# A change to a kernel

A Trainium2 kernel in raw Bass. Each change is traced through the code before it is run; then its result is given, and at the end why.

## The inputs

From the reference program:

~~~python
D_MODEL = 1024
BATCH = 1
SEQ = 256
DEPTH = 1
HEAD_DIM = 64
DIL_GROUPS = ((128, 1), (512, 4), (2048, 16))
A_HEADS_PER_GROUP = 4
A_HEADS = A_HEADS_PER_GROUP * len(DIL_GROUPS)
A_OUT = A_HEADS_PER_GROUP * HEAD_DIM
B_HEADS = 4
B_V_DIM = 2 * HEAD_DIM
B_OUT = B_HEADS * B_V_DIM
C_HEADS = 4
C_OUT = C_HEADS * HEAD_DIM
IDX_HEADS = 8
IDX_DIM = 64
TOPK_MAX = 256
D_FF = 2816
NUM_BUCKETS = 32
MAX_DISTANCE = 2048
BIAS_HEADS = A_HEADS + B_HEADS + C_HEADS
Q_BLOCK = 128
RMS_EPS = 1e-6
A_QKV_COLS = 3 * A_HEADS * HEAD_DIM
B_QK_COLS = 4 * B_HEADS * HEAD_DIM
B_V_COLS = B_HEADS * B_V_DIM
C_COLS = C_HEADS * HEAD_DIM + 2 * HEAD_DIM
IDX_COLS = IDX_HEADS * IDX_DIM + IDX_DIM + IDX_HEADS
GATE_COLS = 3 * D_MODEL
N_IN = A_QKV_COLS + B_QK_COLS + B_V_COLS + C_COLS + IDX_COLS + GATE_COLS
DEPTH_2 = 2
MEM_LEN = 256
MLA_HEADS = 8
MLA_NOPE = 64
MLA_ROPE = 32
MLA_V = 64
MLA_Q_RANK = 384
MLA_KV_RANK = 256
ROPE_BASE = 10000.0
NSA_HEADS = 8
NSA_KV_HEADS = 2
NSA_DH = 64
def setup_inputs(seed=0):
    out = dict(first_inputs(seed))
    for name, value in second_inputs(seed + 1).items():
        if name != "x":
            out[name + "_2"] = value
    return out
def setup_inputs(seed=0):
    import zlib
    import numpy as np
    out = dict(_drawn_inputs(seed))
    spreads = {}
    factors = {'diff_lambda': 6.145,
     'ffn2_norm': 3.001,
     'ln_in_g_2': 2.715,
     'ln_mem_g_2': 8.0,
     'ln_mem_b_2': 5.563,
     'mla_cq_g_2': 8.0,
     'mla_ckv_g_2': 8.0,
     'nsa_pe_k_2': 8.0,
     'nsa_w1_k_2': 3.304,
     'nsa_b1_k_2': 8.0,
     'nsa_w2_k_2': 3.446,
     'nsa_pe_v_2': 8.0,
     'nsa_b1_v_2': 8.0,
     'ffn_conv_b_2': 6.474}
    for name, (base, spread) in spreads.items():
        noise = np.random.default_rng([zlib.crc32(name.encode()), seed]).standard_normal(out[name].shape)
        drawn = base * np.exp(spread * noise) if base else spread * noise
        out[name] = __import__('jax').numpy.asarray(drawn.astype(out[name].dtype))
    for name, factor in factors.items():
        out[name] = (out[name] * factor).astype(out[name].dtype)
    return out
~~~

## The kernel

This version passes the check below. Parts that the changes do not touch are left out, as marked.

~~~python
import math
from contextlib import ExitStack
import numpy as np
import concourse.bass as bass
from concourse import mybir
F32 = mybir.dt.float32
ALU = mybir.AluOpType
ACT = mybir.ActivationFunctionType
AX = mybir.AxisListType
P = 128
T = 256
TT = T // P
D = 1024
KD = D // P
# ... lines 15 to 25 left out
LAYERS = 2
# ... lines 27 to 31 left out
C_IQ, C_IK, C_IW = 4224, 4736, 4800
# ... lines 33 to 36 left out
N_LIN = 1976
# ... lines 38 to 40 left out
W_DUP, W_SEL, W_END = 30096, 30608, 31120
# ... lines 42 to 50 left out
UPS, DOWNS = 11, len(DOWN)
FIRST_PANELS = [1] + [2] * (UPS - 1) + [1] * DOWNS + [1] * 16 + [1] * 3 + [1] * 2 + [2] * UPS + [1] * DOWNS
LAYER_PANELS = [1] * 4 + [1] * 2 + [2, 1, 2, 1] + [1] + [1] * 2 + [1] + [1] * 2 + [1] * 2 + [2] * UPS + [1] * DOWNS
N_FIRST, N_LAYER = len(FIRST_PANELS), len(LAYER_PANELS)
EVERY_PANEL = FIRST_PANELS + LAYER_PANELS * LAYERS
(P_UP1, P_DN1, P_WIN, P_BRA, P_OUT1, P_UP2, P_DN2) = (0, 11, 17, 33, 36, 38, 49)
(L_WIN, L_UQ, L_UKV, L_OUT, L_WQ, L_WO, L_UP, L_DN) = (N_FIRST + x for x in (0, 4, 5, 11, 14, 16, 18, 29))
L_CMP, L_WK, L_WV = ([N_FIRST + x for x in pair] for pair in ((6, 8), (7, 9), (10, 13)))
(G_UP1, G_WIN, G_UP2) = (0, 11, 27)
G_LAYER = 26
(H_WIN, H_UQ, H_UKV, H_WK, H_WV, H_WQ, H_UP) = (38 + x for x in (0, 4, 6, 8, 10, 13, 15))
(B_N1, B_H1, B_N2, B_IDX, B_A, B_B, B_C, B_O, B_Y, B_N3, B_H2, B_MEM) = (0, 4, 25, 29, 32, 38, 42, 44, 48, 52, 56, 67)
B_LAYER = 39
(E_X, E_CQ, E_CW, E_NSA, E_MLA, E_O, E_X1, E_OX, E_X2) = (71 + x for x in (0, 4, 8, 10, 15, 23, 27, 31, 35))
# ... lines 65 to 74 left out
def turn_bank(b):
    if B_H1 <= b < B_N2 or B_IDX <= b < B_O or B_H2 <= b < E_X:
# ... lines 77 to 79 left out
    for b0 in (B_N1, B_N2, B_N3):
        if b0 <= b < b0 + 4:
            return (4, 3, 4, 3)[b - b0]
    if b >= E_X:
        for b0, banks in ((E_X, (4, 3, 4, 3)), (E_X1, (4, 6, 4, 3)), (E_X2, (4, 3, 4, 3))):
            if b0 <= (b - E_X) % B_LAYER + E_X < b0 + 4:
                return banks[(b - E_X) % B_LAYER + E_X - b0]
# ... lines 87 to 93 stand in the diff
F_GATE = F_WIN + WINS
F_OUT1 = F_GATE + GATES
F_UP2 = F_OUT1 + 2
F_DN2 = F_UP2 + UPS
F_LWIN = F_DN2 + DOWNS
F_LOUT = F_LWIN + LWINS
F_LQ = F_LOUT + 2
F_LWO = F_LQ + LQS
F_LUP = F_LWO + 2
F_DN = F_LUP + UPS
F_LAYER = LWINS + 2 + LQS + 2 + UPS + DOWNS
C_UP1, C_WIN, C_SIDE, C_UP2, C_LWIN = 0, UPS, UPS + WINS, UPS + WINS + GATES, 2 * UPS + WINS + GATES
C_LQ, C_LUP, C_LAYER = C_LWIN + LWINS, C_LWIN + LWINS + LQS, LWINS + LQS + UPS
A_UP1, A_WIN, A_OUT1, A_UP2, A_LWIN, A_LOUT, A_LQ, A_LWO, A_LUP, A_LAYER = 0, 2, 4, 6, 8, 10, 12, 14, 16, 10
OUT_FORMS = [F_OUT1] + [f + F_LAYER * l for l in range(LAYERS) for f in (F_LOUT, F_LWO)]
OF_OUTS = [f + d for f in OUT_FORMS for d in range(2)]
def fourths(f):
    return f + 1 - sum(x <= f for x in OF_OUTS)
FOURTH_ON_VECTOR = [F_UP1, F_UP1 + 1, F_UP2, F_UP2 + 1] + [f + F_LAYER * l for l in range(LAYERS) for f in [F_LQ + j for j in range(LQS)] + [F_LUP + j for j in range(UPS)]]
APART = (F_WIN, F_LWIN, F_LWIN + F_LAYER)
FORM_PANELS = list(range(P_UP1, P_WIN + WINS)) + [P_WIN + 10 + q for q in range(GATES)] + [P_OUT1, P_OUT1 + 1] + list(range(P_UP2, P_UP2 + UPS + DOWNS)) + \
    [n + N_LAYER * l for l in range(LAYERS) for n in [L_WIN + j for j in range(LWINS)] + [L_OUT, L_OUT + 1] + [L_WQ + j for j in range(LQS)] + [L_WO, L_WO + 1] + [L_UP + j for j in range(UPS)] + [L_DN + d for d in range(DOWNS)]]
LAYER_NORMS = (10, 11, 12, 13, 15, 16, 17, 18, 19, 20)
# ... lines 117 to 122 stand in the diff
    half = BUCKETS // 2
    large = half + (np.log(nf / np.float32(half)) / np.float32(math.log(2048 / half))
                    * np.float32(BUCKETS - half)).astype(np.int32)
    return np.where(n < half, n, np.minimum(large, BUCKETS - 1))
def constants():
    p = np.arange(P)
    ident = np.eye(P, dtype=np.float32)
    flip = ident[::-1].copy()
# ... lines 131 to 157 left out
def at(value, per, l):
    return value if l is None else value + per * l
def unit(kind, n, tile):
    keys = T if kind == "X" else 2 * NC if kind == "K" else P * (tile + 1)
    subs = 3 if kind == "A" else 4 if kind == "K" else 2
    return dict(kind=kind, n=n, tile=tile, keys=keys, subs=subs, pitch=512 if kind == "C" else keys, nk=1 if kind == "K" else keys // P,
# ... lines 164 to 178 left out
def two_blocks_kernel(nc, a, out):
    ctx = ExitStack()
    with ctx:
# ... lines 182 to 186 left out
        XT = sb("x_t", [P, KD, T])
        ring = sb("ring", [P, RING, SLOT])
        W = sb("work", [P, W_END])
# ... lines 190 to 230 left out
        HT = w(W_HT, KF, T)
        Y = w(W_Y, TT, D)
        HS = [w(W_HS + 1408 * k, KF // 2, P) for k in range(3)]
        XS = [w(W_O1 + 512 * k, KD // 2, P) for k in range(4)]
        slots = w(W_L, 2, 5, 256)
        TEMPS = W_L + 1024
# ... lines 237 to 259 left out
        P2 = w(0, TT, N_LIN)
# ... lines 261 to 297 left out
        group_free = sem("group_free")
# ... lines 299 to 306 left out
        first_done, first_out = sem("first_done"), sem("first_out")
# ... lines 308 to 349 left out
            return PS[:, (g % 2) * 1024:(g % 2) * 1024 + 1024]
        def bank(b):
            return ALL[:, 512 * b:512 * b + 512]
        def corners(j):
            x, y, z = [bank(b) for b in ((0, 1, 2) if j % 2 == 0 else (6, 7, 3))]
            return {1: bank(5)[:, (j % 2) * 256:(j % 2) * 256 + 256], 2: x[:, 0:256], 6: x[:, 256:512],
                    7: y[:, 0:256], 5: y[:, 256:512], 4: z[:, 0:256], 3: z[:, 256:512]}
# ... lines 357 to 365 stand in the diff
        def quarters(n, chunks, pitch):
            v = ring[:, n % RING, 0:chunks * pitch].rearrange("p (i q c) -> p i q c", q=2, c=pitch)
            h = pitch // 2
            return v[:, :, 0, 0:h], v[:, :, 0, h:pitch], v[:, :, 1, 0:h], v[:, :, 1, h:pitch]
        def sums_of_weights(f, chunks, pitch):
            if F_GATE <= f < F_GATE + GATES:
                q = f - F_GATE
# ... lines 373 to 376 left out
                return [v[:, 0], v[:, 1], quarters(FORM_PANELS[f], chunks, pitch)[2]]
            if f in OF_OUTS:
# ... lines 379 to 386 left out
                return [t2, t3, quarters(FORM_PANELS[f], chunks, pitch)[2]]
            if f in APART:
                return [w(o, chunks // 2, pitch // 2) for o in (W_MEM, W_MEM + 1024, W_L)]
            return [w(W_FORMS + 3072 * (f % 2) + 1024 * t, chunks // 2, pitch // 2) for t in range(3)]
        def moving(f, n, chunks, pitch):
            b11, t1, b21, b22 = quarters(n, chunks, pitch)
            t2, t3, t4 = sums_of_weights(f, chunks, pitch)
            return {1: b11, 2: b21, 3: b22, 4: t4, 5: t1, 6: t2, 7: t3}
# ... lines 395 to 400 left out
        def branch_bank(j, i, h):
            return bank({"a": (0, 1, 2, 3), "c": (6, 7, 0, 1), "b": (2, 3, 6, 7)}[j][2 * h + i])
        def totals(l):
            order = (5, 6, 7, 3, 0, 1, 2) if l is None else (5, 6, 7, 3, 4, 1, 0)
            return {p: bank(b) for p, b in zip(STREAM, order)}
        def share_bank(p):
            return bank({1: 0, 2: 1, 6: 2, 5: 3, 3: 6, 7: 7, 4: 1}[p])
        block = ctx.enter_context(nc.Block())
        @block.sync
        def _(sp):
# ... lines 411 to 418 left out
            sp.dma_start(GB[:, 0, :], bass.AP(gain.tensor, gain.offset, [[0, P], [1, D]])).then_inc(first_norm_in, 16)
# ... lines 420 to 423 left out
            def load(n, parts):
                free(n)
                for dst, src in parts:
                    sp.dma_start(dst, src).then_inc(w_loaded[n % RING], 16)
            def slot(n, k, cols, at_col=0, width=None):
                v = ring[:, n % RING, 0:k * cols].rearrange("p (k c) -> p k c", k=k)
                return v[:, :, at_col:at_col + (width or cols)]
            def rows(src, k0, k):
                return src[k0 * P:(k0 + k) * P, :].rearrange("(k p) c -> p k c", p=P)
            def up(n0, wg, wu):
                for j in range(UPS):
                    n, c = n0 + j, 256 * j
                    gate, up_part = (slot(n, KD, 512, 0, 256), wg(c)), (slot(n, KD, 512, 256, 256), wu(c))
                    if n == 0:
                        sp.dma_start(*gate).then_inc(first_gate_in, 16)
                        x_tile(1)
                        load(n, [up_part])
                        bias_inputs()
                    else:
                        load(n, [gate, up_part])
            def cols(name):
                v = a[name][0].rearrange("(k p) c -> p k c", p=P)
                return lambda c: v[:, :, bass.ds(c, 256)]
            def down(n0, name):
                k0 = 0
                for j, k in enumerate(DOWN):
                    load(n0 + j, [(slot(n0 + j, k, D), rows(a[name][0], k0, k))])
# ... lines 451 to 454 left out
            for j in range(8):
                n = P_WIN + j
                load(n, [(slot(n, KD, 512), win[:, :, 512 * j:512 * j + 512])])
            load(P_WIN + 8, [(slot(P_WIN + 8, KD, 512), win[:, :, 4096:4608])])
            load(P_WIN + 9, [(slot(P_WIN + 9, KD, 512, 0, 200), win[:, :, 4608:4808])])
            for j in range(6):
# ... lines 461 to 463 left out
                load(n, [(slot(n, KD, 512), win[:, :, C_GATE + 512 * GATE_ORDER[j]:C_GATE + 512 * GATE_ORDER[j] + 512])])
            sp.wait_ge(panel_done, P_WIN + 15)
            for j, (name, k) in enumerate((("w_branch_a", 2), ("w_branch_c", 2), ("w_branch_b", 4))):
                load(P_BRA + j, [(slot(P_BRA + j, k, D), rows(a[name][0], 0, k))])
            for j in range(2):
                load(P_OUT1 + j, [(slot(P_OUT1 + j, 4, D), rows(a["w_out"][0], 4 * j, 4))])
            up(P_UP2, cols("ffn2_w_gate"), cols("ffn2_w_up"))
            down(P_DN2, "ffn2_w_down")
            def lay(name, l, k0, k, per):
                return a[name].rearrange("l (k p) c -> p (l k) c", p=P)[:, bass.ds(per * l + k0, k), :]
            for l in range(LAYERS):
# ... lines 475 to 481 stand in the diff
                    load(n, [(slot(n, KD, 512), lay("xa_wkv_2", l, 0, KD, KD)[:, :, c:c + 512])])
                for j, name in enumerate(("nsa_w1_k_2", "nsa_w1_v_2")):
                    n = q + L_CMP[j]
                    dst, src = slot(n, 16, P), lay(name, l, 0, 16, 16)
                    load(n, [(dst[0:HD], src[0:HD]), (dst[HD:P], src[HD:P])])
                    memory_columns(q + L_WK[j], 512 * j)
                memory_columns(q + L_WV[0], 1024)
                for j in range(2):
                    load(q + L_OUT + j, [(slot(q + L_OUT + j, 4, D), lay("w_out_2", l, 4 * j, 4, 8))])
                memory_columns(q + L_WV[1], 1536)
                for j in range(2):
                    n = q + L_WQ + j
                    load(n, [(slot(n, KD, 512), lay("xa_wq_2", l, 0, KD, KD)[:, :, 512 * j:512 * j + 512])])
                for j in range(2):
                    load(q + L_WO + j, [(slot(q + L_WO + j, 4, D), lay("xa_wo_2", l, 4 * j, 4, 8))])
                def lcols(c0):
                    v = a["ffn_w_up_2"].rearrange("l (k p) c -> p (l k) c", p=P)
                    return lambda c: v[:, bass.ds(KD * l, KD), bass.ds(c + c0, 256)]
                up(q + L_UP, lcols(DFF), lcols(0))
                k0 = 0
                for j, k in enumerate(DOWN):
                    load(q + L_DN + j, [(slot(q + L_DN + j, k, D), lay("ffn_w_down_2", l, k0, k, KF))])
                    k0 += k
            for i in range(TT):
                sp.wait_ge(rows_ready, 13 + i + PER_Y * LAYERS)
                sp.dma_start(out[0, i * P:(i + 1) * P, :], X[:, i, :]).then_inc(done, 16)
            sp.wait_ge(done, 16 * TT)
        @block.gpsimd
        def _(pool):
            def every(src):
                return bass.AP(src.tensor, src.offset, [[0, P], [1, src.shape[0]]])
            def fourth_sums(fs):
                for f in fs:
# ... lines 515 to 521 stand in the diff
                    pool.wait_ge(forms_ready, f + 1)
                    if F_GATE <= f < F_GATE + GATES:
                        pool.wait_ge(part_done, 2 * (C_SIDE + f - F_GATE) + 1)
                    t2, _, t4 = sums_of_weights(f, chunks, pitch)
                    nc.gpsimd.tensor_tensor(t4, quarters(n, chunks, pitch)[2], t2, ALU.subtract).then_inc(fourth_ready, 1)
            def row(name, n, l):
                return bass.AP(a[name].tensor, 0, [[0, P], [1, n * LAYERS]])[:, bass.ds(l * n, n)]
            def parameters(l):
                cw = a["ffn_conv_w_2"].rearrange("l t (c p) -> (l t) c p", p=P)
                cb = a["ffn_conv_b_2"].rearrange("l (c p) -> l c p", p=P)
                for t in range(3):
                    pool.dma_start(W[44 * (t % 2):44 * (t % 2) + 44, V_CW + P * (t // 2):V_CW + P * (t // 2) + P],
                                   cw[bass.ds(3 * l + t, 1), :, :].rearrange("o c p -> (o c) p")).then_inc(p_in, 16)
                pool.dma_start(W[44:88, V_CW + P:V_CW + 2 * P],
                               cb[bass.ds(l, 1), :, :].rearrange("o c p -> (o c) p")).then_inc(p_in, 16)
                pool.dma_start(CG[:, 0:384], row("mla_cq_g_2", 384, l)).then_inc(p_in, 16)
                pool.dma_start(CG[:, 384:640], row("mla_ckv_g_2", 256, l)).then_inc(p_in, 16)
                for j, s in enumerate("kv"):
                    pool.dma_start(small[:, 64 - 64 * j:128 - 64 * j],
                                   a[f"nsa_w2_{s}_2"].rearrange("l p c -> (l p) c")[bass.ds(P * l, P), :]).then_inc(p_in, 16)
                    pool.dma_start(b1[:, j:j + 1],
                                   a[f"nsa_b1_{s}_2"].rearrange("l (p o) -> (l p) o", o=1)[bass.ds(P * l, P), :]).then_inc(p_in, 16)
                    with nc.allow_non_contiguous_dma("32 position rows of 64, turned"):
                        pool.dma_start(pe_t[:, j, :], a[f"nsa_pe_{s}_2"].rearrange(
                            "l (t o) e -> (o e) (l t)", o=2)[:, bass.ds(16 * l, 16)]).then_inc(p_in, 16)
            pool.wait_ge(bias_vec, 1)
            pool.dma_start(shared[:, 0:384], bass.AP(a["qk_gain"].tensor, 0, [[0, P], [1, 384]])).then_inc(s_in, 16)
            pool.dma_start(shared[:, 384:640], bass.AP(a["diff_lambda"].tensor, 0, [[0, P], [1, 256]])).then_inc(s_in, 16)
            pool.dma_start(bo_gain, bass.AP(a["diff_out_norm"].tensor, 0, [[0, P], [1, P]])).then_inc(s_in, 16)
            pool.dma_start(bias_rows, bvec[0:BIAS_HEADS, :]).then_inc(d_out, 16)
            pool.wait_ge(d_out, 16)
            pool.dma_start(raw_bias, bass.AP(bias_rows.tensor, 0, [[1, P], [384, BIAS_HEADS], [1, T]])).then_inc(h_in, 16)
# ... lines 554 to 593 left out
            for l in range(LAYERS):
                fourth_sums(range(F_LWIN + F_LAYER * l, F_LOUT + F_LAYER * l))
                pool.wait_ge(panel_done, L_WIN + N_LAYER * l + LWINS)
# ... lines 597 to 600 left out
                nc.gpsimd.memset(W[MQ:P, V_QTM:V_QTM + 16 * T], 0.0).then_inc(pads_zero, 1)
                pool.drain()
                pool.wait_ge(comp_in, at(1, 1, l))
                nc.gpsimd.memset(W[:, V_KTN:V_KTN + 3 * T], 0.0).then_inc(pads_zero, 1)
                pool.wait_ge(rows_ready, at(14, PER_Y, l))
                for k, (g, b) in enumerate((("ln1_g_2", "ln1_b_2"), ("ln2_g_2", "ln2_b_2"), ("ln3_g_2", "ln3_b_2"))):
                    if k:
                        pool.wait_ge(rows_ready, at(18 + 4 * k, PER_Y, l))
                    pool.dma_start(GB[:, 0, :], row(g, D, l)).then_inc(g_in, 16)
                    pool.dma_start(GB[:, 1, :], row(b, D, l)).then_inc(g_in, 16)
# ... lines 611 to 615 left out
        def _(pe):
            mm = nc.tensor.matmul
# ... lines 618 to 620 left out
            def group(g, l=None):
                g = at(g, G_LAYER, l)
                if g >= 2:
                    pe.wait_ge(group_free, g - 1)
# ... lines 625 to 638 left out
            def shared_product(n0, f0, a0, b_turned, turn_tile, l=None):
                n0 = at(n0, N_LAYER, l)
                k = OUT_FORMS.index(f0)
                acts = stationary(XT, XS[0:3], 0)
# ... lines 643 to 673 left out
            def expand(n0, f0, g0, c0, h0, a0, b_turned, turn_first_tile, turn_second_tile, h_batch, flip):
                acts = stationary(XT, XS[0:3], 0)
# ... lines 676 to 682 left out
                def head(j):
# ... lines 684 to 688 left out
                    if c0 + j:
                        pe.wait_ge(first_out, c0 + j)
# ... lines 691 to 695 left out
                def tail(j):
                    arrived(n0 + j)
# ... lines 698 to 736 left out
                product(1, 2)
                pe.wait_ge(fourth_ready, fourths(f0))
                half_turned(b_turned, 2, l)
                half_turned(b_turned, 3, l)
                product(0, 4)
            def project(n0, count, f0, g0, c0, a0, b_turned, turn_tile, l=None):
# ... lines 743 to 751 stand in the diff
                    group(g0 + j)
                    pe.wait_ge(first_out, c0 + j)
                def head(j):
                    banks_free(j)
                    product(j, 1).then_inc(first_done, 1)
                    product(j, 2)
# ... lines 758 to 773 left out
                for j in range(2, count):
                    head(j)
                    tail(j)
                pe.wait_ge(first_out, c0 + count)
            def last_columns(n, g, width, into, l=None):
                n, g = at(n, N_LAYER, l), at(g, G_LAYER, l)
                arrived(n)
                pe.wait_ge(group_free, g - 1)
                for i in range(TT):
                    for k in range(KD):
                        last = mm(into(i)[:, 0:width], XT[:, k, i * P:(i + 1) * P],
                                  ring[:, n % RING, k * 512:k * 512 + width], start=(k == 0), stop=(k == KD - 1))
                last.then_inc(panel_done, 1)
            def expand_turned(n0, count, f0, g0, c0, a0, b_turned, turn_tile, l):
                n0, g0 = at(n0, N_LAYER, l), at(g0, G_LAYER, l)
                acts = stationary(XT, XS[0:3], 0)
                steps = [(c, i) for c in range(2) for i in range(KD // 2)]
                def product(j, p, some=steps):
                    weights = moving(f0 + j, n0 + j, KD, 512)[p]
                    for c, i in some:
                        last = mm(corners(j)[p][:, c * P:(c + 1) * P], weights[:, i, c * P:(c + 1) * P], acts[p][:, i, :],
                                  start=(i == 0), stop=(i == KD // 2 - 1))
                    return last
                def banks_free(j):
                    arrived(n0 + j)
                    group(g0 + j)
                    pe.wait_ge(first_out, c0 + j)
# ... lines 801 to 823 left out
                pe.wait_ge(first_out, c0 + count)
            def contract(n0, f0, g_last, h0, l=None, turn_hidden=None, between={}):
                n0 = at(n0, N_LAYER, l)
                g_last = at(g_last, G_LAYER, l)
                acts, sums = stationary(HT, HS, 1), totals(l)
# ... lines 829 to 836 left out
                for d in range(DOWNS - 2):
                    arrived(n0 + d)
                    pe.wait_ge(hidden_sums, h0 + ends[d])
                    for p in STREAM:
                        if p == 6:
                            pe.wait_ge(forms_ready, f0 + d + 1)
                        if d == 0 and p == 1:
                            pe.wait_ge(group_free, g_last)
                        if d == 0 and p == (3 if l is not None else 7):
                            pe.wait_ge(group_free, g_last + 1)
# ... lines 847 to 873 left out
            def batch(b, blocks, l=None):
# ... lines 875 to 878 left out
                for x in blocks:
                    rows_in, width = x.shape[0], x.shape[1]
# ... lines 881 to 883 left out
            def half_turned(b0, c, l=None):
                pe.wait_ge(turned_out, at(b0 + c + 1, B_LAYER, l))
# ... lines 886 to 933 left out
            def attend(units, u0, l=None, between={}):
# ... lines 935 to 960 left out
                def value(j):
# ... lines 962 to 969 left out
                    for n, (s, kb) in enumerate(blocks):
                        pt = PTS[:, u % 2, n * P:(n + 1) * P]
                        first = n == 0 if k == "A" else kb == 0
# ... lines 973 to 987 left out
            def flip_biases(c):
# ... lines 989 to 993 left out
                mm(bank(turn_bank(b)), flip, raw_bias[:, 2 * c:2 * c + 2, :], start=True, stop=True).then_inc(turned, 1)
# ... lines 995 to 998 left out
            def turn_and_biases():
                turn_tile(B_N1, 1, 1, 1)
                pe.wait_ge(c_in, 48)
                mm(bank(7)[0:BIAS_HEADS, 0:384], relb, onehot, start=True, stop=True).then_inc(bias_mm, 1)
# ... lines 1003 to 1014 left out
            def gate_panel(q, relus, between):
# ... lines 1016 to 1019 left out
                pe.wait_ge(first_out, C_SIDE + q)
# ... lines 1021 to 1039 left out
            def late_gate_piece(piece):
                def between():
                    n, i, k0 = P_WIN + 15, piece // 4, 2 * (piece % 4)
                    if piece == 1:
                        pe.wait_ge(group_free, G_WIN + 15)
# ... lines 1045 to 1052 left out
            def late_gate_out():
                pe.wait_ge(group_free, G_WIN + 16)
# ... lines 1055 to 1057 left out
            def index_scores(u, q):
                def scores():
                    pe.wait_ge(turned_out, B_IDX + 3)
                    pe.wait_ge(group_free, G_WIN + 10 + q)
# ... lines 1062 to 1072 left out
            def turn_index(c):
                def turn():
                    if c == 0:
                        pe.wait_ge(heads_ready, 3)
                    chunks = [P1[:, :, C_IQ + j * P:C_IQ + (j + 1) * P] for j in (2 * c, 2 * c + 1)] if c < 2 else [dup[:, 0, :, :]]
# ... lines 1078 to 1096 left out
            pe.wait_ge(group_free, G_WIN + 14)
            pe.wait_ge(first_out, C_SIDE + GATES)
# ... lines 1099 to 1147 left out
            for l in range(LAYERS):
                def turn_tile_of(b0, src, ready, half, l):
                    def turn(i, h):
                        turn_rows(b0, src, ready, l, half, [i], [h])
                    return turn
                def turn_mixed(b0, units, ready, l):
                    def turn(i):
                        if i == 0:
                            pe.wait_ge(unit_done, at(units, U2, l))
                            turn_rows(b0, O1, None, l, None, [0])
                        else:
# ... lines 1159 to 1165 stand in the diff
                batch(E_CQ + 3, [P2[:, i, D_CKV + j * P:D_CKV + (j + 1) * P] for j in range(2) for i in range(TT)], l)
                pe.wait_ge(p_in, at(PARAMS, PARAMS, l))
                for j in range(2):
                    batch(E_CW + j, [CW[0:88, j, :]], l)
                def turn_columns(b, columns):
                    batch(E_NSA + b, [P2[:, i, c:c + HD] for c in columns for i in range(TT)], l)
                pe.wait_ge(group_free, at(H_WIN + 3, G_LAYER, l))
                for j in range(2):
                    batch(E_NSA + j, [P2[:, i, D_NQ + m * P:D_NQ + (m + 1) * P] for m in (2 * j, 2 * j + 1) for i in range(TT)], l)
# ... lines 1175 to 1179 left out
                pe.wait_ge(group_free, at(H_WIN + 4, G_LAYER, l))
                batch(E_NSA + 4, [P2[:, i, c:c + P] for c in (D_KS, D_KW) for i in range(TT)], l)
                def memory_keys(j, blocks):
# ... lines 1183 to 1186 left out
                    for c in blocks:
                        for k in range(KD):
                            last = mm(o[:, c * T:(c + 1) * T], ring[:, n % RING, k * 512 + c * P:k * 512 + (c + 1) * P],
# ... lines 1190 to 1192 left out
                def compressed(j):
                    n = at(L_CMP[j], N_LAYER, l)
                    arrived(n)
                    for t in range(16):
                        last = mm(bank(6 + j)[:, 0:30], ring[:, n % RING, t * P:(t + 1) * P],
# ... lines 1198 to 1230 left out
                def values_between(i, half):
                    def between():
                        if (i, half) == (0, 0):
                            pe.wait_ge(group_free, at(H_WK + 2, G_LAYER, l))
                        memory_values(0, (i,), (1, 3), range(4 * half, 4 * half + 4))
                    return between
                pe.wait_ge(group_free, at(H_WK + 1, G_LAYER, l))
# ... lines 1238 to 1242 left out
                pe.wait_ge(group_free, at(H_WV + 2, G_LAYER, l))
# ... lines 1244 to 1247 left out
                def turn_over_values(i, h):
                    if (i, h) == (1, 0):
                        pe.wait_ge(group_free, at(H_WV + 3, G_LAYER, l))
                    turn_x1(i, h)
                expand_turned(L_WQ, LQS, F_LQ + F_LAYER * l, H_WQ, C_LQ + C_LAYER * l, A_LQ + A_LAYER * l, E_X1, turn_over_values, l)
                pe.wait_ge(group_free, at(H_WQ + 2, G_LAYER, l))
                attend(UNITS_X, U1 + len(UNITS_2), l)
                shared_product(L_WO, F_LWO + F_LAYER * l, A_LWO + A_LAYER * l, E_OX, turn_mixed(E_OX, U1 + len(UNITS_2) + 2, 23, l), l)
                expand_turned(L_UP, UPS, F_LUP + F_LAYER * l, H_UP, C_LUP + C_LAYER * l, A_LUP + A_LAYER * l, E_X2, turn_tile_of(E_X2, X, 25, 13, l), l)
                contract(L_DN, F_DN + F_LAYER * l, H_UP + 10, UPS * (2 + l), l)
        @block.scalar
        def _(act):
            copy, activation = nc.scalar.copy, nc.scalar.activation
            def rstd(k, n, l=None):
                act.wait_ge(var_ready, at(k + 1, PER_RSTD, l))
                if k in LAYER_NORMS:
                    activation(RS[:, 0:1], AG[:, 1:2], ACT.Ln, bias=eps_ln)
                else:
                    activation(RS[:, 0:n], VR[:, 0:n], ACT.Ln)
                act.drain()
                activation(RS[:, 0:n], RS[:, 0:n], ACT.Exp, scale=-0.5).then_inc(rstd_ready, 1)
            def rstd_tiles(k, l=None):
                for i in range(TT):
                    rstd(k + i, 1, l)
            def batch_out(b, dst, parts=P, l=None, scale=1.0):
# ... lines 1273 to 1275 left out
                src = bank(turn_bank(b))[0:parts, 0:n]
# ... lines 1277 to 1279 left out
            def turned_rows(b0, dst, l=None, batches=range(4)):
                for c in batches:
                    i, h = c // 2, c % 2
                    batch_out(b0 + c, dst[:, 4 * h:4 * h + 4, i * P:(i + 1) * P], P, l)
            def last_columns(n, g, dst, width, source, l=None):
                act.wait_ge(panel_done, at(n + 1, N_LAYER, l))
                act.wait_ge(group_free, at(g, G_LAYER, l))
                for i in range(TT):
                    last = copy(dst(i), source(i)[:, 0:width])
                last.then_inc(group_free, 1)
            def rstd_and_turn(k, b0, l_norm=None, l=None):
# ... lines 1291 to 1300 stand in the diff
                first(0)
                turned_rows(b0, XT, l, range(2, 4))
                for j in range(1, count):
                    first(j)
                    if j in between:
                        between[j]()
            def first_copies(g0, c0, turn_second_tile, h_batch, flip):
                def first(j):
                    act.wait_ge(first_done, c0 + j + 1)
                    copy(slots[:, j % 2, 4, :], corners(j)[1]).then_inc(first_out, 1)
                def silu(j):
                    act.wait_ge(group_free, g0 + j + 1)
# ... lines 1313 to 1316 left out
                first(0)
                turn_second_tile()
                first(1)
                for j in range(1, UPS):
                    if j > 1:
                        first(j)
# ... lines 1323 to 1328 left out
            def attend(units, u0, l=None, between={}):
# ... lines 1330 to 1344 left out
                def out_of_psum(j):
# ... lines 1346 to 1351 left out
                    copy(PTS[:, u % 2, 0:n], PT[:, o:o + n]).then_inc(probs_out, 1)
                n = len(units)
                for j in range(n + 2):
                    if j in between:
                        between[j]()
# ... lines 1357 to 1360 left out
            def evacuate(n, j, g, dst, width, l=None):
# ... lines 1362 to 1366 left out
                for i in range(TT):
                    last = copy(dst(i), o[:, i * 512:i * 512 + width])
                last.then_inc(group_free, 1)
            logs_and_exps = "natural_log_exp_and_others"
            nc.scalar.preload_act_table_set(logs_and_exps)
            def flipped(c):
                if c is not None:
                    batch_out(flip_batch(c), TB[:, 2 * c:2 * c + 2, :])
            rstd(0, 1)
            turned_rows(B_N1, XT, None, range(2))
# ... lines 1377 to 1383 stand in the diff
                t = TEMPS + 1024 * ((q + 1) % 2)
                copy(W[:, t:t + 256], corners(q + 1)[1]).then_inc(first_out, 1)
            def gate(q):
                act.wait_ge(group_free, G_WIN + 11 + q)
                activation(gates[q], gates[q], ACT.Sigmoid)
            def late_gate_out():
                act.wait_ge(panel_done, P_WIN + 16)
                for i in range(TT):
                    last = copy(gates[5][:, i, :], bank(1 + 2 * i))
                last.then_inc(group_free, 1)
# ... lines 1394 to 1400 left out
            def batch_out_keys(b, pairs):
                act.wait_ge(turned, b + 1)
                o, c = bank(turn_bank(b)), 0
# ... lines 1404 to 1408 left out
            rstd(6, 10)
# ... lines 1410 to 1416 left out
            def heads_of_b(c):
                if c == 0:
                    batch_out(B_B, P1[:, 0, 768:1280])
                elif c == 1:
                    act.wait_ge(turned, B_B + 2)
                    activation(qb(2), bank(turn_bank(B_B + 1))[:, 0:T], ACT.Copy)
                    activation(qb(3), bank(turn_bank(B_B + 1))[:, T:512], ACT.Copy).then_inc(turned_out, 1)
# ... lines 1424 to 1463 left out
            attend(UNITS_1, 0, None, {9: late_gate_out, LAST_B + 8: lambda: rstd(7, 8), U1: lambda: batch_out(B_O, XT[:, 0:2, :])})
# ... lines 1465 to 1467 left out
            act.wait_ge(group_free, G_WIN + 15)
# ... lines 1469 to 1473 left out
            rstd(8, 1)
            turned_rows(B_N3, XT, None, range(2))
            rstd(9, 1)
            first_copies(G_UP2, C_UP2, lambda: turned_rows(B_N3, XT, None, range(2, 4)), h_batch_2, lambda j: None)
            nc.scalar.preload_act_table_set(logs_and_exps)
            rstd_tiles(10)
            for b in range(4):
                i, h = b // 2, b % 2
                act.wait_ge(turned, B_MEM + b + 1)
                for c in range(4):
                    k = 4 * h + c
                    last = activation(MEMT[:, k, i * P:(i + 1) * P], bank(turn_bank(B_MEM + b))[:, c * P:(c + 1) * P], ACT.Identity,
# ... lines 1486 to 1503 stand in the diff
                    turned_columns(b)
                act.wait_ge(turned_out, at(E_NSA + 4, B_LAYER, l))
                act.dma_start(W[HD:P, V_KTN:V_KTN + 4 * T - 1], W[0:HD, V_KTN + 1:V_KTN + 4 * T]).then_inc(shift_in, 16)
                for j in range(2):
                    evacuate(L_UKV, j, H_UKV + j, lambda t: KV[:, t, 512 * j:512 * j + 512], 512, l)
                b = at(E_NSA + 4, B_LAYER, l)
                act.wait_ge(turned, b + 1)
                both_keys = bank(turn_bank(b)).rearrange("p (a b) -> p a b", a=2)
# ... lines 1512 to 1516 left out
                def projected(n, g, scale, dst):
                    act.wait_ge(panel_done, at(n + 1, N_LAYER, l))
                    activation(dst, psum_pair(g).rearrange("p (a b) -> p a b", a=4), ACT.Copy, scale=scale).then_inc(group_free, 1)
# ... lines 1520 to 1534 left out
                for s, o in ((0, 0), (1, 64)):
                    r = slice(HD * s, HD * s + HD)
                    copy(in_pairs[r, :, s, :], PO[r, o:o + 30].rearrange("p (g n) -> p g n", g=2))
                for h in range(4):
                    r = slice(32 * h, 32 * h + 32)
                    last = copy(VBD[r, :, HD * h:HD * h + HD], PO[r, 512:640].rearrange("p (g e) -> p g e", g=2))
                last.then_inc(comp_used, 1)
                projected(L_WK[1], H_WK + 1, T ** -0.5, XK[1])
                def memory_values(j, banks, groups):
                    act.wait_ge(panel_done, at(L_WV[j] + 1, N_LAYER, l))
                    for i in range(TT):
                        last = copy(XV[j][i], bank(banks[i]))
                    last.then_inc(group_free, groups)
# ... lines 1548 to 1551 left out
                def first_out_of(c0, j):
                    act.wait_ge(first_done, c0 + j + 1)
                    copy(SCR[:, 2560 + 256 * (j % 2):2816 + 256 * (j % 2)], corners(j)[1]).then_inc(first_out, 1)
# ... lines 1555 to 1563 left out
                def first(j):
                    first_out_of(C_LUP + C_LAYER * l, j)
                def first_taps(j):
                    act.wait_ge(group_free, at(H_UP + j + 1, G_LAYER, l))
# ... lines 1568 to 1585 left out
        def _(dve):
            v = nc.vector
            dr = dve.drain
            def rstd(k, n, eps, scale, l=None, meanwhile=None):
                dr()
                v.tensor_scalar(VR[:, 0:n], VR[:, 0:n], scale, eps, ALU.mult, ALU.add).then_inc(var_ready, 1)
                if meanwhile:
                    meanwhile()
                dve.wait_ge(rstd_ready, at(k + 1, PER_RSTD, l))
# ... lines 1595 to 1680 left out
            def gathered(k, scale_new, scale_old, l=None):
                o = totals(l)
                quads = X[:, :, :].rearrange("p i (h c) -> p (i h) c", h=2)
                def add(rank, x):
                    p = LAST[rank]
                    if rank == len(LAST) - 1:
                        dve.wait_ge(panel_done, FORM_PANELS[(F_DN1, F_DN2, F_DN, F_DN + F_LAYER)[k] + DOWNS - 1] + 1)
# ... lines 1688 to 1714 left out
            def weight_sum_steps(f, chunks, pitch):
                n = FORM_PANELS[f]
                b11, b12, b21, b22 = quarters(n, chunks, pitch)
                t2, t3, t4 = sums_of_weights(f, chunks, pitch)
# ... lines 1719 to 1727 left out
                def first():
# ... lines 1729 to 1735 left out
                return [third, first, second]
            def weight_sums(f, chunks, pitch):
                for step in weight_sum_steps(f, chunks, pitch):
                    step()
            def act_sums(acts, sums, first_tile):
                a1 = slice(first_tile * P, first_tile * P + P)
                a2 = slice((1 - first_tile) * P, (1 - first_tile) * P + P)
                even, odd = acts[:, 0::2, :], acts[:, 1::2, :]
# ... lines 1744 to 1752 left out
                if b is not None:
                    dve.wait_ge(turned_out, b + 1)
                _, last = act_sums(HT[:, 2 * j:2 * j + 2 * n, :], [x[:, j:j + n, :] for x in HS], 1)
                last.then_inc(hidden_sums, n)
            def down_sums(f0, d):
                weight_sums(f0 + d, DOWN[d], D)
# ... lines 1759 to 1778 stand in the diff
                mid.then_inc(acts_ready, 1)
                last.then_inc(acts_ready, 1)
                weight_sums(f0 + 1, KD, 512)
# ... lines 1782 to 1788 stand in the diff
            def network(g0, f0, c0, h0, b_last_turn, h_batch, then=lambda: None):
                dve.wait_ge(turned_out, b_last_turn)
                mid, last = act_sums(XT, XS[0:3], 0)
                mid.then_inc(acts_ready, 1)
                last.then_inc(acts_ready, 1)
                then()
                for j in range(UPS):
                    s, o = slots[:, j % 2, :, :], corners(j)
                    two = lambda x: x.rearrange("p (a b) -> p a b", a=2)
                    x, y, z = [two(bank(b)) for b in ((0, 1, 2) if j % 2 == 0 else (6, 7, 3))]
                    if j >= 2:
                        hidden_sums_of(j - 2, h_batch(j - 2))
                    dve.wait_ge(first_out, c0 + j + 1)
                    dve.wait_ge(part_done, 2 * (c0 + j) + 1)
                    v.tensor_tensor(s[:, 0:4:3, :], s[:, 4:5, :].to_broadcast([P, 2, 256]), x, ALU.add)
                    dr()
                    dve.wait_ge(part_done, 2 * (c0 + j) + 2)
                    v.tensor_tensor(s[:, 1:3, :], s[:, 3:4, :].to_broadcast([P, 2, 256]), y, ALU.add)
# ... lines 1807 to 1810 left out
                    v.tensor_tensor(s[:, 1:3, :], s[:, 1:3, :], z, ALU.add).then_inc(group_free, 1)
                    if j + 2 < UPS:
                        weight_sums(f0 + j + 2, KD, 512)
# ... lines 1814 to 1833 left out
            def attend(units, u0, l=None, between={}):
                def logits(j):
# ... lines 1836 to 1848 left out
                    elif x["kind"] == "K":
# ... lines 1850 to 1857 left out
                        v.tensor_tensor(L3, L3, MX[:, b4, :, None].to_broadcast([P, 8, NC]), ALU.subtract).then_inc(logits_ready, 1)
# ... lines 1859 to 1894 left out
                def output(j):
# ... lines 1896 to 1905 left out
                    if k == "K":
                        v.tensor_tensor(RC[:, b4, :], RC[:, b4, :], ngate[:, i, 0::3], ALU.mult)
                        dr()
                        v.tensor_tensor(O1[:, i, 512:1024].rearrange("p (h e) -> p h e", h=8), o.rearrange("p (h e) -> p h e", h=8),
                                        RC[:, b4, :, None].to_broadcast([P, 8, HD]), ALU.mult).then_inc(unit_done, 1)
# ... lines 1911 to 1939 left out
            def bias_and_second_panel():
                dve.wait_ge(bias_mm, 1)
                v.tensor_tensor(bvec[0:BIAS_HEADS, :], bank(7)[0:BIAS_HEADS, 0:384], bmask, ALU.add).then_inc(bias_vec, 1)
# ... lines 1943 to 1987 left out
            dve.wait_ge(group_free, G_WIN + 10)
# ... lines 1989 to 2141 left out
            for l in range(LAYERS):
# ... lines 2143 to 2167 left out
                dve.wait_ge(group_free, at(H_WK, G_LAYER, l))
# ... lines 2169 to 2217 left out
                def up_combined(j, c0, into):
# ... lines 2219 to 2221 left out
                    dve.wait_ge(first_out, c0 + j + 1)
                    dve.wait_ge(part_done, 2 * (c0 + j) + 1)
                    v.tensor_tensor(up_parts(0, 640, 2, into), p1[:, None, :, :].to_broadcast([P, 2, 2, P]), x, ALU.add)
                    dr()
                    dve.wait_ge(part_done, 2 * (c0 + j) + 2)
# ... lines 2227 to 2230 left out
                    return lambda: v.tensor_tensor(up_parts(1, 384, 2, into), up_parts(1, 384, 2, into), z, ALU.add).then_inc(group_free, 1)
# ... lines 2232 to 2236 left out
                f0, c0 = F_LQ + F_LAYER * l, C_LQ + C_LAYER * l
# ... lines 2238 to 2251 left out
                f0, c0 = F_LUP + F_LAYER * l, C_LUP + C_LAYER * l
# ... lines 2253 to 2323 left out
~~~

## The check

Each version is built for the chip and then run in the instruction-level simulator with its race detector on. The run must end, and the outputs must be finite and agree with the reference within bounds. A version can fail by a data race, a semaphore race, a deadlock, NaN or inf, wrong values, a read of memory that it has not written, or a refusal by the build. The simulator fills memory that was never written with NaN and refuses most reads of bytes that still belong to an earlier tile.

## Change 1, to the kernel above

~~~diff
--- before.py
+++ after.py
@@ -87,7 +87,7 @@
     return 4 + b % 2
 def turn_before(b):
     return next((x for x in range(b - 1, -1, -1) if turn_bank(x) == turn_bank(b)), None)
-WINS, LWINS, LQS = 9, 3, 2
+WINS, LWINS, LQS = 9, 4, 2
 GATE_ORDER = (0, 1, 4, 5, 2, 3)
 GATES = 5
 F_UP1, F_DN1, F_WIN = 0, UPS, UPS + DOWNS
@@ -117,6 +117,10 @@
 PER_RSTD, PER_Y, PER_SIG, PER_NORM = 7, 14, 1, 6
 STREAM, LAST = (1, 2, 6, 5, 7, 3, 4), (1, 6, 7, 5, 4, 3, 2)
 SHARES = (1, 2, 6, 5, 3, 7)
+LAST_WIDTH = N_LIN - 1536
+NARROW = [F_LWIN + LWINS - 1 + F_LAYER * l for l in range(LAYERS)]
+def pitch_of(f):
+    return LAST_WIDTH if f in NARROW else 512
 def rel_bucket(n):
     n = np.asarray(n)
     nf = np.maximum(n, 1).astype(np.float32)
@@ -357,9 +361,9 @@
         def row_corners(j):
             c = corners(j)
             return {1: c[1], 2: c[2], 6: c[6], 5: c[7], 7: c[5], 3: c[4], 4: c[3]}
-        def two_at(o1, o2):
-            v = W[:, o1:o1 + 256]
-            return bass.AP(v.tensor, v.offset, [list(v.ap[0]), [o2 - o1, 2], [1, 256]])
+        def two_at(o1, o2, width=256):
+            v = W[:, o1:o1 + width]
+            return bass.AP(v.tensor, v.offset, [list(v.ap[0]), [o2 - o1, 2], [1, width]])
         def two_blocks_at(o1, o2):
             v = W[:, o1:o1 + 512]
             return bass.AP(v.tensor, v.offset, [list(v.ap[0]), [o2 - o1, 2], [1, 512]])
@@ -475,7 +479,7 @@
                 q = N_LAYER * l
                 for j in range(4):
                     n, width = q + L_WIN + j, min(512, N_LIN - 512 * j)
-                    load(n, [(slot(n, KD, 512, 0, width), lay("w_in_2", l, 0, KD, KD)[:, :, 512 * j:512 * j + width])])
+                    load(n, [(slot(n, KD, width), lay("w_in_2", l, 0, KD, KD)[:, :, 512 * j:512 * j + width])])
                 load(q + L_UQ, [(slot(q + L_UQ, 3, 768), lay("mla_w_uq_2", l, 0, 3, 3))])
                 load(q + L_UKV, [(slot(q + L_UKV, 2, D), lay("mla_w_ukv_2", l, 0, 2, 2))])
                 def memory_columns(n, c):
@@ -515,7 +519,7 @@
                     if f in FOURTH_ON_VECTOR:
                         continue
                     n = FORM_PANELS[f]
-                    chunks, pitch = KD, 512
+                    chunks, pitch = KD, pitch_of(f)
                     for f_down in (F_DN1, F_DN2, F_DN, F_DN + F_LAYER):
                         if f_down <= f < f_down + DOWNS:
                             chunks, pitch = DOWN[f - f_down], D
@@ -743,9 +747,10 @@
                 n0, g0 = at(n0, N_LAYER, l), at(g0, G_LAYER, l)
                 acts = stationary(XT, XS, 0)
                 def product(j, p, chunks=range(KD // 2)):
-                    rhs = moving(f0 + j, n0 + j, KD, 512)[p]
+                    pitch = pitch_of(f0 + j)
+                    rhs = moving(f0 + j, n0 + j, KD, pitch)[p]
                     for i in chunks:
-                        last = mm(row_corners(j)[p], acts[p][:, i, :], rhs[:, i, :], start=(i == 0), stop=(i == KD // 2 - 1))
+                        last = mm(row_corners(j)[p][:, 0:pitch // 2], acts[p][:, i, :], rhs[:, i, :], start=(i == 0), stop=(i == KD // 2 - 1))
                     return last
                 def banks_free(j):
                     arrived(n0 + j)
@@ -1159,7 +1164,6 @@
                             turn_rows(b0, O1, ready, l, None, [1])
                     return turn
                 project(L_WIN, LWINS, F_LWIN + F_LAYER * l, H_WIN, C_LWIN + C_LAYER * l, A_LWIN + A_LAYER * l, E_X, turn_tile_of(E_X, X, 13, 9, l), l)
-                last_columns(L_WIN + 3, H_WIN + 3, N_LIN - 1536, lambda i: bank(6 + i), l)
                 pe.wait_ge(rows_ready, at(16, PER_Y, l))
                 for j in range(3):
                     batch(E_CQ + j, [P2[:, i, D_CQ + j * P:D_CQ + (j + 1) * P] for i in range(TT)], l)
@@ -1291,10 +1295,11 @@
                 for i in range(TT):
                     rstd(k + i, 1, l_norm)
                     turned_rows(b0, XT, l, range(2 * i, 2 * i + 2))
-            def project_copies(k, b0, count, c0, l_norm=None, l=None, between={}):
+            def project_copies(k, b0, f0, count, c0, l_norm=None, l=None, between={}):
                 def first(j):
                     act.wait_ge(first_done, c0 + j + 1)
-                    copy(W[:, TEMPS + 1024 * (j % 2):TEMPS + 1024 * (j % 2) + 256], corners(j)[1]).then_inc(first_out, 1)
+                    h = pitch_of(f0 + j) // 2
+                    copy(W[:, TEMPS + 1024 * (j % 2):TEMPS + 1024 * (j % 2) + h], corners(j)[1][:, 0:h]).then_inc(first_out, 1)
                 rstd(k, 1, l_norm)
                 turned_rows(b0, XT, l, range(2))
                 rstd(k + 1, 1, l_norm)
@@ -1377,7 +1382,7 @@
             rstd(1, 1)
             first_copies(G_UP1, C_UP1, lambda: turned_rows(B_N1, XT, None, range(2, 4)), h_batch_1, flipped)
             nc.scalar.preload_act_table_set(logs_and_exps)
-            project_copies(2, B_N2, WINS, C_WIN, None, None, {4: lambda: rstd(4, 48), 7: lambda: rstd(5, 32)})
+            project_copies(2, B_N2, F_WIN, WINS, C_WIN, None, None, {4: lambda: rstd(4, 48), 7: lambda: rstd(5, 32)})
             last_columns(P_WIN + 9, G_WIN + 9, lambda t: P1[:, t, 4608:4808], 200, lambda i: bank(4)[:, 256 * i:256 * i + 256])
             def gate_first(q):
                 act.wait_ge(first_done, C_SIDE + q + 1)
@@ -1486,18 +1491,18 @@
                                       scale=mem_gain[:, 0, k:k + 1], bias=mem_gain[:, 1, k:k + 1])
                 last.then_inc(turned_out, 1)
             for l in range(LAYERS):
-                project_copies(12 if l == 0 else 19, E_X, LWINS, C_LWIN + C_LAYER * l, None if l == 0 else l - 1, l)
+                project_copies(12 if l == 0 else 19, E_X, F_LWIN + F_LAYER * l, LWINS, C_LWIN + C_LAYER * l, None if l == 0 else l - 1, l)
                 rstd(14, 4, l)
                 for j in range(3):
                     batch_out(E_CQ + j, CQT[:, j, :], P, l)
                 batch_out(E_CQ + 3, CKVT, P, l)
                 for j in range(2):
                     batch_out(E_CW + j, CWT[:, 2 * j:2 * j + 2, :].rearrange("p a b -> p (a b)"), P, l)
-                last_columns(L_WIN + 3, H_WIN + 3, lambda t: P2[:, t, 1536:N_LIN], N_LIN - 1536, lambda i: bank(6 + i), l)
                 def turned_columns(b):
                     batch_out(E_NSA + b, KTN[0:HD, 2 * (b - 2):2 * (b - 2) + 2, :], HD, l)
                 for b in range(2):
                     batch_out(E_NSA + b, QTN[:, 2 * b:2 * b + 2, :], P, l, scale=HD ** -0.5)
+                act.wait_ge(group_free, at(H_WIN + 4, G_LAYER, l))
                 for j in range(2):
                     evacuate(L_UQ, j, H_UQ + j, lambda t: QM[:, t, 384 * j:384 * j + 384], 384, l)
                 for b in range(2, 4):
@@ -1759,20 +1764,21 @@
             def combined(f, cj, parity, c, row, after_sixth=lambda: None, after_fifth=lambda: None):
                 two = lambda x: x.rearrange("p (a b) -> p a b", a=2)
                 o, t = row_corners(parity), TEMPS + 1024 * parity
-                x, y, z = [two(bank(b)) for b in ((0, 1, 2) if parity == 0 else (6, 7, 3))]
-                first, u2, u43 = W[:, t:t + 256], W[:, t + 256:t + 512], two(W[:, t + 512:t + 1024])
+                h = pitch_of(f) // 2
+                x, y, z = [two(bank(b))[:, :, 0:h] for b in ((0, 1, 2) if parity == 0 else (6, 7, 3))]
+                first, u2, u43 = W[:, t:t + h], W[:, t + 256:t + 256 + h], two(W[:, t + 512:t + 1024])[:, :, 0:h]
                 dve.wait_ge(first_out, cj + 1)
                 dve.wait_ge(part_done, 2 * cj + 1)
-                v.tensor_tensor(two_at(c, t + 256), first[:, None, :].to_broadcast([P, 2, 256]), x, ALU.add)
+                v.tensor_tensor(two_at(c, t + 256, h), first[:, None, :].to_broadcast([P, 2, h]), x, ALU.add)
                 dr()
                 after_sixth()
                 dve.wait_ge(part_done, 2 * cj + 2)
-                v.tensor_tensor(u43, u2[:, None, :].to_broadcast([P, 2, 256]), y, ALU.add)
+                v.tensor_tensor(u43, u2[:, None, :].to_broadcast([P, 2, h]), y, ALU.add)
                 dr()
-                v.tensor_tensor(W[:, row + c + 256:row + c + 512], u43[:, 1, :], o[5], ALU.add)
+                v.tensor_tensor(W[:, row + c + h:row + c + 2 * h], u43[:, 1, :], o[5][:, 0:h], ALU.add)
                 after_fifth()
                 dve.wait_ge(panel_done, FORM_PANELS[f] + 1)
-                v.tensor_tensor(two_at(c + 256, row + c), u43, z, ALU.add).then_inc(group_free, 1)
+                v.tensor_tensor(two_at(c + h, row + c, h), u43, z, ALU.add).then_inc(group_free, 1)
             def project(f0, count, g0, c0, columns, row, b_last_turn, between={}):
                 dve.wait_ge(turned_out, b_last_turn)
                 mid, last = act_sums(XT, XS, 0)
@@ -1782,7 +1788,7 @@
                 for j in range(count):
                     combined(f0 + j, c0 + j, j % 2, columns + 512 * j, row)
                     if j + 2 < count or f0 == F_WIN:
-                        weight_sums(f0 + j + 2, KD, 512)
+                        weight_sums(f0 + j + 2, KD, pitch_of(f0 + j + 2))
                     if j in between:
                         dr()
                         between[j]()
~~~

### Trace

1. Hunks in order.
   - `LWINS` 3→4: shifts every later `F_L*`, `C_L*` and `FORM_PANELS` entry.
   - New `LAST_WIDTH`, `NARROW`, `pitch_of`.
   - `two_at` gets a width.
   - The SP load of `w_in_2` packs the ring slot at pitch `width`.
   - Pool `fourth_sums` takes its pitch from `pitch_of`.
   - PE `product` in `project` takes a narrower rhs and output.
   - PE loses `last_columns(L_WIN + 3, ...)` on banks 6 and 7.
   - ACT `project_copies` takes `f0` and copies `h` columns into TEMPS.
   - ACT call sites change; ACT loses its `last_columns` and gains a wait on `group_free`.
   - DVE `combined` works on `h`.
   - DVE `project` passes `pitch_of` to `weight_sums`.

2. Numbers. UPS=11 and DOWNS=6 (P_DN1=11, P_WIN=17), so F_WIN=17, F_GATE=26, F_OUT1=31, F_UP2=33, F_DN2=44, F_LWIN=50. New F_LOUT=54, F_LQ=56, F_LWO=58, F_LUP=60, F_DN=71, F_LAYER=27, next F_LWIN=77. `LAST_WIDTH` = 1976-1536 = 440, h=220, `NARROW`=[53, 80]. `FORM_PANELS` appends `L_WIN + j for j in range(LWINS)`, so entry 53 is panel L_WIN+3. `F_LAYER` sums the same four forms, and C_LAYER=4+2+11=17. All names used by `NARROW` are defined above it.

3. Load and ring layout. `slot(n, KD, 440)` views `ring[..., 0:3520]` as 8 rows of 440, and the source is `512*3 : 512*3+440`. `quarters(n, 8, 440)` splits the same 3520 elements as i=4, q=2, c=440, with halves 0:220 and 220:440. Does any reader still use 512? The removed `last_columns` read `k * 512`, and it is gone from the layer. Product, pool and the `weight_sums` call in the loop all use 440. Panels 0 to 2 have width 512, so their layout is unchanged.

4. DVE weight sums. j=0 makes f=52 at 512, j=1 makes f=53 at `pitch_of(53)`=440; j=2 and 3 make none, since 4<4 is false. Slots are `W_FORMS + 3072 * (f % 2)`: 51 odd, 52 even, 53 odd. Could 53 overwrite 51 while PE reads it? `combined(j=1)` first executes `dve.wait_ge(panel_done, FORM_PANELS[f] + 1)` for f=51, and the sums follow. The t4 buffer of 51 is also read before that panel ends. Closed by that wait.

5. Pool. `fourth_sums(range(F_LWIN..., F_LOUT...))` now yields four forms; none is in `FOURTH_ON_VECTOR`. It waits `forms_ready >= f+1`, then writes t4 as [P,4,220] from SBUF operands, which GpSimd may read. The following wait `panel_done >= L_WIN + N_LAYER*l + LWINS` moves to after the fourth panel, and `project` carries that panel on the PE queue without needing the later memsets.

6. PE banks. `row_corners(3)` uses odd parity: banks 6, 7, 3 and the upper half of bank 5. `group(g0+3)` waits `group_free >= g0+2`, meaning panels 0 and 1 are combined; panel 1 is the last odd one. `first_out >= c0+3` covers bank 5's earlier contents. Outputs are `[:, 0:220]` against rhs [128,220]: shapes match, within one bank.

7. After the project. Does the first transpose batch collide with bank 5? E_CQ=75 gives `4 + 75 % 2` = bank 5. `project` ends with `pe.wait_ge(first_out, c0 + count)`, now c0+4, so ACT has copied corner 1 of j=3. Batches in banks 4 and 5 are apart from DVE's reads of 6, 7, 3. The Trainium skill's PSUM page makes the hazard bank by quadrant, so separate banks are safe.

8. L_UQ groups. H_UQ=42 relative to H_WIN=38; even parity is banks 0 and 1, with a wait of `group_free >= H_WIN+3`. Banks 0 to 2 last belonged to j=2, released by that third increment. Group 43 is banks 2 and 3; bank 3 is read by j=3, and the wait is `>= H_WIN+4`, which is DVE's j=3 increment. `compressed` writes banks 6 and 7 after the wait on H_WIN+4 that precedes E_NSA+4. Closed.

9. `group_free` counts. The old stream was three DVE increments and one from ACT; now four from DVE. Can ACT's `evacuate` increment mix with DVE's fourth? The added `act.wait_ge(group_free, at(H_WIN + 4, G_LAYER, l))` stands before the L_UQ evacuations, so value H_WIN+4 belongs only to DVE. G_LAYER=26 stays right.

10. Does that added wait hang? ACT reaches it after four `first` copies, `rstd(14)`, the CQ, CKV and CW batches and two E_NSA batches. DVE's j=3 increment needs `first_out >= c0+4` (given in `project_copies`), `part_done` and `panel_done` from PE's `project`, and nothing from later ACT lines. PE's E_NSA+0/1 need H_WIN+3 only. If a DVE `between` step at j=2 asks for `rstd_ready`, ACT still gets there: head(3) needs only g0+2. The arguments of the layer's DVE `project` call are in lines left out.

11. ACT TEMPS. j=3 writes the slot of j=1, `[t, t+220)`. PE's `first_done` for j=3 followed `group_free >= g0+2`, so DVE had finished reading j=1's temps. Closed by `group(g0 + j)`.

12. DVE `combined`, j=3, c=1536, row presumed N_LIN since P2 is `w(0, TT, N_LIN)`. Writes: [1536,1756) and u2 at t+256; u43 at t+512 and t+768, 220 each; row half [3732,3952); then [1756,1976) and [3512,3732). The union is exactly the two rows' last 440 columns, ending at 3952 = 2*1976. Each tensor_tensor has one PSUM operand, and broadcast shapes [P,2,220] match. The drains between dependent writes remain. For h=256 every expression reduces to the old one.

13. Consumers of P2's last columns. PE's KS/KW batch waits H_WIN+4, now DVE's completion increment on the last write. The earlier [3732,3952) write is by the same engine, ahead of a `panel_done` wait rather than a drain. Does the increment cover it? The two instructions belong to one engine that the Trainium skill describes as a strict FIFO, and its VectorE page has the next op start only when the pipe is empty unless not held; the unchanged first panels use that same pair of lines with wider operands. The narrow panel adds no new ordering: every engine reader still waits on the later instruction's increment.

14. Slot parity downstream. F_LQ moves from 55 (odd) to 56 (even) in layer 0 and is 83 (odd) in layer 1. Consecutive forms still alternate, and 53 is done before LQ. Whether another view overlies the even W_FORMS slot when F_LQ is summed is in left-out lines; LQ uses both slots within two panels, so little room is left for a clash.

15. The XS sums live one panel longer. Their next DVE writer comes after `combined(3)`, which waits on the last `panel_done`; PE's batches follow the project in queue. No fault appears in the printed lines. The riskiest new access is the L_UQ and transposes' reuse of banks 3 and 5, closed by `group(g)` and `pe.wait_ge(first_out, c0 + count)`. What remains open is the unseen DVE call and the parity shift, so the forecast is a pass with some reserve.

Verdict before the run: it passes the check (chance of passing: 72 in 100).

### Result

The version passed the check. It also gave the right result on a Trainium2 chip.

## Why change 1 passed

A near version failed with a semaphore race:

~~~text
SemaphoreRace: Activation (I-7168) increments semaphore 109:group_free from 42 to 43 and is not ordered after PE (I-3035)'s wait for it >= 42, which can be met by DVE (I-9711) (incremented it to 42) and also by this update: on hardware the wait may pass after either.
~~~

From that version to this one:

~~~diff
--- before.py
+++ after.py
@@ -1503,4 +1503,5 @@
                 for b in range(2):
                     batch_out(E_NSA + b, QTN[:, 2 * b:2 * b + 2, :], P, l, scale=HD ** -0.5)
+                act.wait_ge(group_free, at(H_WIN + 4, G_LAYER, l))
                 for j in range(2):
                     evacuate(L_UQ, j, H_UQ + j, lambda t: QM[:, t, 384 * j:384 * j + 384], 384, l)
~~~

The easiest place to break was the fourth `group_free` increment of each layer. Before the change, ACT made it in `last_columns`, so ACT's own program order put it ahead of the L_UQ evacuations. Now DVE's `combined` makes it at j=3, raising the count from 41 to `H_WIN + 4` = 42 in layer 0, and ACT's next increment comes from `evacuate(L_UQ, 0, ...)`.

Under the `group` rule, group `H_UQ` = 42 needs only `group_free` >= 41, so PE may compute it and ACT may evacuate it while DVE still combines the fourth panel. The added `act.wait_ge(group_free, at(H_WIN + 4, G_LAYER, l))` puts DVE's 42 before ACT's 43.

The near version lacks exactly that line. Its message states the rule: PE's wait for >= 42 could be met by DVE I-9711 or by Activation I-7168. That PE wait is likely the one in `group` for group 43 or the one before the `E_NSA + 4` batch; the message names only I-3035. An early pass could let PE take bank 3 under DVE's read of z, or transpose unfinished columns of `P2` (not run).

The trace in hindsight. The forecast was right. Steps 9 and 10 decided it: step 9 asked whether ACT's increment could mix with DVE's fourth and closed on the added wait; step 10 showed that the wait does not hang. The near version's message confirms step 9's risk.



Step 5's match of `fourth_ready` counts inside `project`, step 8's bank use by the L_UQ products, step 13's claim about every reader and step 15's next writer of XS rest partly on left-out lines. Step 14's "little room is left for a clash" is a guess. The pass settles, for the simulator, the parity shift of F_LQ (55 to 56, and 83 in layer 1) and the unseen DVE call; the chip gave the right result too.

To carry over. When a change moves an increment of a shared counting semaphore from one engine to another, check that the old engine's next increment on it is ordered after the moved one, or else after each wait that counts the moved one; program order no longer supplies the first of these.
